# FFN down-projection with paired high/low activations in one 512-column matmul, and a bank-aware list scheduler

A Trainium2 kernel in Tile, reviewed for correctness before it was run.

## The reference

~~~python
import jax, jax.numpy as jnp
from jax import lax
import numpy as np
D_MODEL = 1024
BATCH = 1
SEQ = 256
DEPTH = 2
HEAD_DIM = 64
ATT_HEADS = D_MODEL // 128
ATT_WIDTH = ATT_HEADS * HEAD_DIM
DILATED_CONFIGS = ((128, 1), (512, 4), (2048, 16))
BLOCK = 128
ROPE_THETA = 10000.0
RWKV_HEAD = 64
RWKV_HEADS = D_MODEL // 128
RWKV_WIDTH = RWKV_HEADS * RWKV_HEAD
DECAY_LORA = 64
AAA_LORA = 64
GATE_LORA = 128
RWKV_COLS = 3 * RWKV_WIDTH + DECAY_LORA + AAA_LORA + GATE_LORA
GMLP_CHUNK = 128
GMLP_GROUPS = 8
GMLP_WIDTH = D_MODEL // 2
GMLP_GROUP_DIM = GMLP_WIDTH // GMLP_GROUPS
N_BRANCH = 3
IN_COLS = 3 * ATT_WIDTH + RWKV_COLS + 2 * GMLP_WIDTH + N_BRANCH * D_MODEL
D_FF = 2816
CONV_WIDTH = 3
RMS_EPS = 1e-6
LN_EPS = 1e-5
GN_EPS = 64e-5
kernel_name = 'hybrid_gated_parallel_mixer_block'
def rms_norm(x, g):
    xf = x.astype(jnp.float32)
    y = xf * lax.rsqrt(jnp.mean(xf * xf, axis=-1, keepdims=True) + RMS_EPS)
    return (y * g).astype(x.dtype)
def layer_norm(x, g, b, eps):
    xf = x.astype(jnp.float32)
    mu = jnp.mean(xf, axis=-1, keepdims=True)
    var = jnp.mean(jnp.square(xf - mu), axis=-1, keepdims=True)
    return (xf - mu) * lax.rsqrt(var + eps) * g + b
def modulate(h, shift, scale):
    return h * (1.0 + scale[:, None, :]) + shift[:, None, :]
def rope_tables(seq_len):
    inv = 1.0 / (ROPE_THETA ** (jnp.arange(0, HEAD_DIM, 2, dtype=jnp.float32) / HEAD_DIM))
    ang = jnp.arange(seq_len, dtype=jnp.float32)[:, None] * inv[None, :]
    return jnp.cos(ang), jnp.sin(ang)
def apply_rope(t, cos, sin):
    t1, t2 = jnp.split(t.astype(jnp.float32), 2, axis=-1)
    c = cos[None, :, None, :]
    s = sin[None, :, None, :]
    return jnp.concatenate([t1 * c - t2 * s, t2 * c + t1 * s], axis=-1)
def dilated_window_attention(q, k, v, window, dilation):
    B, S, H, Dh = q.shape
    span = window // dilation
    L = -(-S // (dilation * BLOCK)) * BLOCK
    pad = L * dilation - S
    nb = L // BLOCK
    def to_blocks(t):
        t = jnp.pad(t, ((0, 0), (0, pad), (0, 0), (0, 0)))
        t = t.reshape(B, L, dilation, H, Dh).transpose(0, 2, 3, 1, 4)
        return t.reshape(B, dilation, H, nb, BLOCK, Dh)
    def with_prev(t):
        prev = jnp.pad(t, ((0, 0), (0, 0), (0, 0), (1, 0), (0, 0), (0, 0)))[:, :, :, :-1]
        return jnp.concatenate([prev, t], axis=4)
    qb = to_blocks(q)
    kc = with_prev(to_blocks(k))
    vc = with_prev(to_blocks(v))
    s = jnp.einsum('brhnqe,brhnke->brhnqk', qb, kc).astype(jnp.float32) * (Dh ** -0.5)
    qi = jnp.arange(BLOCK)[:, None] + BLOCK
    ki = jnp.arange(2 * BLOCK)[None, :]
    dist = qi - ki
    band = (dist >= 0) & (dist <= span)
    has_prev = (jnp.arange(nb) > 0)[:, None, None] | (ki >= BLOCK)[None]
    mask = band[None] & has_prev
    s = jnp.where(mask, s, -jnp.inf)
    m = jnp.max(s, axis=-1, keepdims=True)
    p = jnp.exp(s - m)
    l = jnp.sum(p, axis=-1, keepdims=True)
    o = jnp.einsum('brhnqk,brhnke->brhnqe', p, vc.astype(jnp.float32)) / l
    lse = (m + jnp.log(l))[..., 0]
    def from_blocks(t):
        tail = t.shape[5:]
        t = t.reshape((B, dilation, H, L) + tail)
        t = jnp.moveaxis(t, 3, 1)
        return t.reshape((B, L * dilation, H) + tail)[:, :S]
    return from_blocks(o), from_blocks(lse)
def dilated_mixture_attention(q, k, v):
    outs, lses = [], []
    for window, dilation in DILATED_CONFIGS:
        o, lse = dilated_window_attention(q, k, v, window, dilation)
        outs.append(o)
        lses.append(lse)
    wts = jax.nn.softmax(jnp.stack(lses, axis=0), axis=0)
    return jnp.sum(wts[..., None] * jnp.stack(outs, axis=0), axis=0)
def token_shift(t):
    return jnp.pad(t, ((0, 0), (1, 0), (0, 0)))[:, :-1]
def wkv7_scan(r, decay, k, v, a, b):
    B, S, H, N = r.shape
    seq = tuple(jnp.moveaxis(t, 1, 0) for t in (r, decay, k, v, a, b))
    def step(state, inp):
        r_t, w_t, k_t, v_t, a_t, b_t = inp
        sa = jnp.einsum('bhij,bhj->bhi', state, a_t)
        state = (state * w_t[:, :, None, :] + sa[..., None] * b_t[:, :, None, :]
                 + v_t[..., None] * k_t[:, :, None, :])
        return state, jnp.einsum('bhij,bhj->bhi', state, r_t)
    _, y = lax.scan(step, jnp.zeros((B, H, N, N), jnp.float32), seq)
    return jnp.moveaxis(y, 0, 1)
def rwkv7_time_mix(p_rwkv, mu, w0, w_up, a0, a_up, g_up, k_k, k_a, r_k, gn_w, gn_b):
    B, S, _ = p_rwkv.shape
    z = p_rwkv.astype(jnp.float32)
    z = z + (token_shift(z) - z) * mu
    o1 = RWKV_WIDTH
    o2 = 2 * RWKV_WIDTH
    o3 = 3 * RWKV_WIDTH
    o4 = o3 + DECAY_LORA
    o5 = o4 + AAA_LORA
    r, k, v = z[..., :o1], z[..., o1:o2], z[..., o2:o3]
    xw, xa, xg = z[..., o3:o4], z[..., o4:o5], z[..., o5:]
    w = -jax.nn.softplus(-(w0 + jnp.tanh(xw) @ w_up)) - 0.5
    a = jax.nn.sigmoid(a0 + xa @ a_up)
    g = jax.nn.sigmoid(xg) @ g_up
    hs = lambda t: t.reshape(B, S, RWKV_HEADS, RWKV_HEAD)
    kk = hs(k * k_k)
    kk = kk / jnp.maximum(jnp.sqrt(jnp.sum(kk * kk, axis=-1, keepdims=True)), 1e-12)
    k = k * (1.0 + (a - 1.0) * k_a)
    r4, k4, v4, a4 = hs(r), hs(k), hs(v), hs(a)
    decay = jnp.exp(-jnp.exp(hs(w)))
    y = wkv7_scan(r4, decay, k4, v4, -kk, kk * a4)
    mu_y = jnp.mean(y, axis=-1, keepdims=True)
    var_y = jnp.mean(jnp.square(y - mu_y), axis=-1, keepdims=True)
    y = (y - mu_y) * lax.rsqrt(var_y + GN_EPS) * gn_w.reshape(RWKV_HEADS, RWKV_HEAD) \
        + gn_b.reshape(RWKV_HEADS, RWKV_HEAD)
    y = y + jnp.sum(r4 * k4 * r_k, axis=-1, keepdims=True) * v4
    return y.reshape(B, S, RWKV_WIDTH) * g
def chunked_spatial_gating(p_uv, ln_g, ln_b, w_s, b_s):
    B, S, _ = p_uv.shape
    z = jax.nn.gelu(p_uv.astype(jnp.float32))
    u, v = z[..., :GMLP_WIDTH], z[..., GMLP_WIDTH:]
    v = layer_norm(v, ln_g, ln_b, LN_EPS)
    nc = S // GMLP_CHUNK
    vg = v.reshape(B, nc, GMLP_CHUNK, GMLP_GROUPS, GMLP_GROUP_DIM)
    causal = jnp.tril(jnp.ones((GMLP_CHUNK, GMLP_CHUNK), dtype=bool))
    ws = jnp.where(causal[None], w_s, 0.0)
    s = jnp.einsum('gij,bcjgd->bcigd', ws, vg) + b_s.T[None, None, :, :, None]
    return u * s.reshape(B, S, GMLP_WIDTH)
def conv_gated_ffn(h, w_up, conv_w, conv_b, w_down):
    S = h.shape[1]
    up = h @ w_up
    a, g = up[..., :D_FF], up[..., D_FF:]
    ap = jnp.pad(a, ((0, 0), (CONV_WIDTH - 1, 0), (0, 0)))
    a = conv_b + sum(conv_w[j] * ap[:, j:j + S] for j in range(CONV_WIDTH))
    return (jax.nn.gelu(a) * g) @ w_down
def setup_inputs(seed: int = 0) -> dict:
    key = jax.random.key(seed)
    ks = jax.random.split(key, 32)
    nrm = lambda k, shape, scale: jax.random.normal(k, shape, jnp.float32) * scale
    L = DEPTH
    return {
        'x': nrm(ks[0], (BATCH, SEQ, D_MODEL), 1.0),
        'c': nrm(ks[1], (BATCH, D_MODEL), 1.0),
        'w_ada': nrm(ks[2], (L, D_MODEL, 6 * D_MODEL), 0.5 * D_MODEL ** -0.5),
        'b_ada': nrm(ks[3], (L, 6 * D_MODEL), 0.02),
        'norm_mix': 1.0 + nrm(ks[4], (L, D_MODEL), 0.05),
        'w_in': nrm(ks[5], (L, D_MODEL, IN_COLS), D_MODEL ** -0.5),
        'rwkv_mu': jax.random.uniform(ks[6], (L, RWKV_COLS), jnp.float32),
        'rwkv_w0': jax.random.uniform(ks[7], (L, RWKV_WIDTH), jnp.float32, minval=-5.0, maxval=-1.0),
        'rwkv_w_up': nrm(ks[8], (L, DECAY_LORA, RWKV_WIDTH), 0.5 * DECAY_LORA ** -0.5),
        'rwkv_a0': nrm(ks[9], (L, RWKV_WIDTH), 0.1),
        'rwkv_a_up': nrm(ks[10], (L, AAA_LORA, RWKV_WIDTH), AAA_LORA ** -0.5),
        'rwkv_g_up': nrm(ks[11], (L, GATE_LORA, RWKV_WIDTH), GATE_LORA ** -0.5),
        'rwkv_k_k': 0.85 + nrm(ks[12], (L, RWKV_WIDTH), 0.05),
        'rwkv_k_a': 1.0 + nrm(ks[13], (L, RWKV_WIDTH), 0.05),
        'rwkv_r_k': nrm(ks[14], (L, RWKV_HEADS, RWKV_HEAD), 0.1),
        'rwkv_gn_w': 1.0 + nrm(ks[15], (L, RWKV_WIDTH), 0.05),
        'rwkv_gn_b': nrm(ks[16], (L, RWKV_WIDTH), 0.02),
        'gmlp_ln_g': 1.0 + nrm(ks[17], (L, GMLP_WIDTH), 0.05),
        'gmlp_ln_b': nrm(ks[18], (L, GMLP_WIDTH), 0.02),
        'gmlp_w_s': nrm(ks[19], (L, GMLP_GROUPS, GMLP_CHUNK, GMLP_CHUNK), 0.5 * GMLP_CHUNK ** -0.5),
        'gmlp_b_s': 1.0 + nrm(ks[20], (L, GMLP_GROUPS, GMLP_CHUNK), 0.05),
        'w_branch': nrm(ks[21], (L, N_BRANCH, ATT_WIDTH, D_MODEL), ATT_WIDTH ** -0.5),
        'w_out': nrm(ks[22], (L, D_MODEL, D_MODEL), D_MODEL ** -0.5),
        'norm_ffn': 1.0 + nrm(ks[23], (L, D_MODEL), 0.05),
        'ffn_w_up': nrm(ks[24], (L, D_MODEL, 2 * D_FF), D_MODEL ** -0.5),
        'ffn_conv_w': nrm(ks[25], (L, CONV_WIDTH, D_FF), CONV_WIDTH ** -0.5),
        'ffn_conv_b': nrm(ks[26], (L, D_FF), 0.02),
        'ffn_w_down': nrm(ks[27], (L, D_FF, D_MODEL), D_FF ** -0.5),
        'norm_final': 1.0 + nrm(ks[28], (D_MODEL,), 0.05),
    }
def reference(x, c, w_ada, b_ada, norm_mix, w_in, rwkv_mu, rwkv_w0, rwkv_w_up, rwkv_a0,
              rwkv_a_up, rwkv_g_up, rwkv_k_k, rwkv_k_a, rwkv_r_k, rwkv_gn_w, rwkv_gn_b,
              gmlp_ln_g, gmlp_ln_b, gmlp_w_s, gmlp_b_s, w_branch, w_out, norm_ffn,
              ffn_w_up, ffn_conv_w, ffn_conv_b, ffn_w_down, norm_final):
    B, S, D = x.shape
    cos, sin = rope_tables(S)
    c_act = jax.nn.silu(c)
    i0 = 3 * ATT_WIDTH
    i1 = i0 + RWKV_COLS
    i2 = i1 + 2 * GMLP_WIDTH
    for l in range(DEPTH):
        mod = c_act @ w_ada[l] + b_ada[l]
        sh1, sc1, gt1, sh2, sc2, gt2 = jnp.split(mod, 6, axis=-1)
        h = modulate(rms_norm(x, norm_mix[l]), sh1, sc1)
        p = h @ w_in[l]
        qkv = p[..., :i0].reshape(B, S, 3, ATT_HEADS, HEAD_DIM)
        q = apply_rope(qkv[:, :, 0], cos, sin)
        k = apply_rope(qkv[:, :, 1], cos, sin)
        y_att = dilated_mixture_attention(q, k, qkv[:, :, 2]).reshape(B, S, ATT_WIDTH)
        y_rwkv = rwkv7_time_mix(p[..., i0:i1], rwkv_mu[l], rwkv_w0[l], rwkv_w_up[l], rwkv_a0[l],
                                rwkv_a_up[l], rwkv_g_up[l], rwkv_k_k[l], rwkv_k_a[l], rwkv_r_k[l],
                                rwkv_gn_w[l], rwkv_gn_b[l])
        y_gmlp = chunked_spatial_gating(p[..., i1:i2], gmlp_ln_g[l], gmlp_ln_b[l], gmlp_w_s[l], gmlp_b_s[l])
        ys = jnp.stack([y_att, y_rwkv, y_gmlp], axis=2).astype(x.dtype)
        gates = jax.nn.sigmoid(p[..., i2:].reshape(B, S, N_BRANCH, D))
        branch = jnp.einsum('bsnw,nwd->bsnd', ys, w_branch[l])
        merged = jnp.sum(gates * branch, axis=2)
        x = x + gt1[:, None, :] * (merged @ w_out[l])
        h = modulate(rms_norm(x, norm_ffn[l]), sh2, sc2)
        x = x + gt2[:, None, :] * conv_gated_ffn(h, ffn_w_up[l], ffn_conv_w[l], ffn_conv_b[l], ffn_w_down[l])
    return rms_norm(x, norm_final)
_drawn_inputs = setup_inputs
def setup_inputs(seed=0):
    import zlib
    import numpy as np
    out = dict(_drawn_inputs(seed))
    spreads = {}
    factors = {'norm_mix': 3.311,
     'rwkv_w_up': 8.0,
     'rwkv_a0': 8.0,
     'rwkv_k_k': 56.696,
     'rwkv_k_a': 5.564,
     'rwkv_gn_w': 35.108,
     'rwkv_gn_b': 64.0,
     'gmlp_ln_g': 24.018,
     'gmlp_ln_b': 60.986,
     'gmlp_b_s': 6.678,
     'ffn_conv_b': 46.748,
     'norm_ffn': 8.0}
    for name, (base, spread) in spreads.items():
        noise = np.random.default_rng([zlib.crc32(name.encode()), seed]).standard_normal(out[name].shape)
        drawn = base * np.exp(spread * noise) if base else spread * noise
        out[name] = __import__('jax').numpy.asarray(drawn.astype(out[name].dtype))
    for name, factor in factors.items():
        out[name] = (out[name] * factor).astype(out[name].dtype)
    return out
~~~

## The kernel before

This version passed the check below.

Parts that the change does not touch are left out, as marked.

~~~python
import heapq
import math
import random
from contextlib import ExitStack
import numpy as np
import concourse.bass as bass
import concourse.tile as tile
from concourse import mybir
from concourse._compat import with_exitstack
F32 = mybir.dt.float32
F32R = mybir.dt.float32r
I32 = mybir.dt.int32
AF = mybir.ActivationFunctionType
OP = mybir.AluOpType
AX = mybir.AxisListType
D = 1024
S = 256
L = 2
KT = D // 128
DFF = 2816
FT = DFF // 128
RMS_EPS = 1e-6
LN_EPS = 1e-5
GN_EPS = 64e-5
KAPPA = math.exp(-0.5)
C = 64
NCH = S // C
# ... lines 28 to 30 left out
VCOL = {}
# ... lines 32 to 36 left out
VL = _o
VN = VL * L + 8 + 8 + 130
CCOL = {}
# ... lines 40 to 45 left out
CN = _o
NCHUNK = 72
WEIGHT = {'att': 0.709, 'gate': 0.525, 'gmlp': 0.525, 'proj': 1.207, 'rwkv0': 0.63, 'rwkv1': 1.228}
ORDER = [
# ... lines 50 to 54 left out
AHEAD = 2
START = 6
SEQ = [(_a[0], int(_a[1]), int(_a[2])) for _a in (
    "A01 W00 W01 A00 A10 A20 W10 W11 A21 A11 W20 A31 A30 A40 W21 A41 "
    "A60 A51 A50 W30 W31 A61 W40 A71 W41 W50 W51 A70"
).split()]
ROUNDS, SEED = 100, 1
FINE = 35
HOLD, SHORT, WAIT, URGENT = ("DVE",), 0.5, 0.15, 10.0
BOOST = {'ahead': 30, 'norm': 100, 'rstd': 3}
MAIN = False
ADA_ENG = ['DVE DVE DVE DVE DVE DVE DVE DVE'.split(), 'DVE PE PE DVE PE DVE PE DVE'.split()]
ADA_AT = [7, 9, 11, 11, 18, 18, 22, 22, 22, 24, 24, 30] + [39 + i * 31 // 28 for i in range(28)]
ADA = []
for _l in range(L):
    for _a in (0, 3):
        ADA += [((_l, _a + 1, _j), (_l, _a, _j)) for _j in range(8)]
        ADA += [((_l, _a + 2, 2 * _j), (_l, _a + 2, 2 * _j + 1)) for _j in range(4)]
H = (slice(0, 64), slice(64, 128))
class Op:
    __slots__ = ("eng", "cost", "alts", "emit", "deps", "raw", "work", "table", "succ", "pred", "cp", "ready", "end",
                 "left", "w", "b", "i", "done", "on")
class Plan:
    LAT = {("ACT", "DVE"): 0.135, ("ACT", "PE"): 0.27, ("ACT", "POOL"): 0.17, ("DVE", "ACT"): 0.13,
           ("DVE", "DVE"): 0.127, ("DVE", "PE"): 0.256, ("DVE", "POOL"): 0.155, ("PE", "ACT"): 0.09,
           ("PE", "DVE"): 0.2, ("POOL", "ACT"): 0.075, ("POOL", "DVE"): 0.075, ("POOL", "PE"): 0.15,
           ("ACT", "ACT"): 0.0, ("PE", "PE"): 0.0, ("POOL", "POOL"): 0.06, ("SP", "SP"): 2.0}
    DMA_LAT = 0.95
    DMA_ISSUE = 1.75
    DMA_BW = 340e3
    def __init__(self, nc):
        self.nc = nc
        self.ops = []
        self.hist = {}
        self.last_main = None
        self.born = {}
        self.ticks = {}
        self.weight = 1.0
        self.boost = 0.0
    def lat(self, a, b, raw=True):
        if a == b:
            return self.LAT[a, a] if raw else 0.0
        return self.DMA_LAT if a == "SP" else self.LAT.get((a, b), 0.13)
    @staticmethod
    def region(ap):
# ... lines 100 to 106 left out
    TICK = 10.24 / 3
    def stream(self, t, cost, work):
        while True:
            k = int(t / self.TICK + 1e-9)
            rate = 1.0 if self.ticks.get(k - 1, 0.0) >= 1.275 else 0.5
            end = (k + 1) * self.TICK
            if t + cost / rate <= end:
                self.ticks[k] = self.ticks.get(k, 0.0) + work
                return t + cost / rate
            d = (end - t) * rate
            self.ticks[k] = self.ticks.get(k, 0.0) + d * work / cost
            work -= d * work / cost
            cost -= (end - t) * rate
            t = end
    def regions(self, aps):
        r = []
        for a in aps:
            if a is None or a.tensor.name not in self.known:
                continue
            n, g = self.region(a)
            if n.startswith(("bk", "sc")):
                g = (0, 1 << 30, 0, 1 << 30)
            dense = g[3] - g[2] == _n(a) or g[1] == 1 << 30
            r.append((n, g, dense))
        return r
    def add(self, eng, cost, emit, outs, ins, main=False, after=None):
        return self.either([(eng, cost, emit)], outs, ins, main, after)
    def either(self, alts, outs, ins, main=False, after=None):
        o = Op()
        o.alts, o.w, o.b = alts, self.weight, self.boost
        o.eng, o.cost, o.emit = alts[0]
        o.cost = min(a[1] for a in alts)
        o.deps, o.raw, o.succ, o.pred, o.cp, o.end, o.left = set(), set(), [], [], 0.0, None, 0
        if after is not None:
            o.deps.update(after if isinstance(after, list) else [after])
        o.i, o.table = len(self.ops), 0
        rd, wr = self.regions(ins), self.regions(outs)
        def hit(a, b):
            return a[0] < b[1] and b[0] < a[1] and a[2] < b[3] and b[2] < a[3]
        def covers(a, b):
            return a[0] <= b[0] and a[1] >= b[1] and a[2] <= b[2] and a[3] >= b[3]
        for n, g, _ in rd:
            for h in self.hist.get(n, ()):
                if h[2] and hit(g, h[0]):
                    o.deps.add(h[1])
                    o.raw.add(h[1])
        for n, g, dense in wr:
            keep = []
            for h in self.hist.get(n, ()):
                if hit(g, h[0]) and h[1] is not o:
                    o.deps.add(h[1])
                    if dense and covers(g, h[0]):
                        continue
                keep.append(h)
            o.deps |= self.born.get(n, set())
            self.hist[n] = keep
        for n, g, _ in rd:
            self.hist.setdefault(n, []).append((g, o, False))
        for n, g, _ in wr:
            self.hist.setdefault(n, []).append((g, o, True))
        if main:
            if self.last_main is not None:
                o.deps.add(self.last_main)
            self.last_main = o
        self.ops.append(o)
        return o
    KEEN = 0.3
    def forward(self, prio):
        ops = self.ops
        free, avail, wait, self.ticks = {}, {}, {}, {}
        for e in ("ACT", "DVE", "PE", "POOL", "SP"):
            free[e], avail[e], wait[e] = 0.0, [], []
        for o in ops:
            o.left, o.done, o.ready = len(o.deps), False, [0.0] * len(o.alts)
        def push(o):
            for n, a in enumerate(o.alts):
                heapq.heappush(wait[a[0]], (o.ready[n], o.i, n, o))
        for o in ops:
            if not o.left:
                push(o)
        order = []
        table, dma = 0, 0.0
        todo = len(ops)
        while todo:
            best = None
            for e in free:
                t, w, a = free[e], wait[e], avail[e]
                while w and (w[0][3].done or w[0][0] <= t):
                    x = heapq.heappop(w)
                    if not x[3].done:
                        heapq.heappush(a, (prio[x[1]], x[1], x[2], x[3]))
                while a and a[0][3].done:
                    heapq.heappop(a)
                if a:
                    st = t
                elif w:
                    st = w[0][0]
                else:
                    continue
                if best is None or st < best[0]:
                    best = (st, e)
            st, e = best
            w, a = wait[e], avail[e]
            while w and w[0][0] <= st:
                x = heapq.heappop(w)
                if not x[3].done:
                    heapq.heappush(a, (prio[x[1]], x[1], x[2], x[3]))
            _, _, n, o = heapq.heappop(a)
            if o.done:
                continue
            cost = o.alts[n][1]
            if e in HOLD and cost > SHORT:
                near = [x for x in w if not x[3].done and x[0] <= st + WAIT and prio[x[1]] < prio[o.i] - URGENT]
                if near:
                    heapq.heappush(a, (prio[o.i], o.i, n, o))
                    free[e] = min(x[0] for x in near)
                    continue
            if len(o.alts) > 1:
                f, c, _ = o.alts[1 - n]
                at = max(free[f], st) + sum(x[3].alts[x[2]][1] for x in avail[f] if not x[3].done and x[0] < prio[o.i])
                if max(at, o.ready[1 - n]) + c < st + cost + (self.KEEN if e == "DVE" else -self.KEEN):
                    t = max(at + c - cost, st + 0.05)
                    heapq.heappush(w, (t, o.i, n, o))
                    if not any(x[3] is o for x in avail[f]) and not any(x[3] is o for x in wait[f]):
                        heapq.heappush(wait[f], (o.ready[1 - n], o.i, 1 - n, o))
                    continue
            o.done = True
            todo -= 1
            o.on = n
            if e == "SP":
                free[e] = st + 0.4
                dma = o.end = max(dma, st + self.DMA_ISSUE) + cost
            elif e == "PE":
                free[e] = o.end = self.stream(st, cost, o.work)
            else:
                if e == "ACT" and o.table and o.table != table:
                    st, table = st + 1.28, o.table
                free[e] = o.end = st + cost
            order.append(o)
            for s, raw in o.succ:
                for m, b in enumerate(s.alts):
                    r = o.end + self.lat(e, b[0], raw)
                    if r > s.ready[m]:
                        s.ready[m] = r
                s.left -= 1
                if not s.left:
                    push(s)
        return max(max(free.values()), dma), order, [o.on for o in ops]
    def backward(self, prio):
        ops = self.ops
        free, avail, wait = {}, {}, {}
        for o in ops:
            o.left, o.ready = len(o.succ), 0.0
        def push(o):
            heapq.heappush(wait.setdefault(o.alts[o.on][0], []), (o.ready, -o.i, o))
        for o in ops:
            if not o.left:
                push(o)
        tail = [0.0] * len(ops)
        n = len(ops)
        while n:
            best = None
            for e in wait:
                t = free.get(e, 0.0)
                w, a = wait[e], avail.setdefault(e, [])
                while w and w[0][0] <= t:
                    o = heapq.heappop(w)[2]
                    heapq.heappush(a, (prio[o.i], -o.i, o))
                if a:
                    st = t
                elif w:
                    st = w[0][0]
                else:
                    continue
                if best is None or st < best[0]:
                    best = (st, e)
            st, e = best
            w, a = wait[e], avail[e]
            while w and w[0][0] <= st:
                o = heapq.heappop(w)[2]
                heapq.heappush(a, (prio[o.i], -o.i, o))
            o = heapq.heappop(a)[2]
            cost = o.alts[o.on][1]
            free[e] = t = st + max(cost, 0.5 if e == "SP" else 0.0)
            tail[o.i] = t
            if e == "SP":
                t += self.DMA_ISSUE
            n -= 1
            for p, raw in o.pred:
                p.ready = max(p.ready, t + self.lat(p.alts[p.on][0], e, raw))
                p.left -= 1
                if not p.left:
                    push(p)
        return tail
    def flush(self):
        ops = self.ops
        for o in ops:
            for d in o.deps:
                raw = d in o.raw
                d.succ.append((o, raw))
                o.pred.append((d, raw))
        for o in reversed(ops):
            m = 0.0
            for s, raw in o.succ:
                m = max(m, s.cp + self.lat(o.eng, s.eng, raw) * o.w)
            o.cp = m + (o.cost + (self.DMA_ISSUE if o.eng == "SP" else 0.0)) * o.w + o.b
        best, rng = None, random.Random(SEED)
        prio = [-o.cp for o in ops]
        self.log = []
        for k in range(ROUNDS):
            r = self.forward(prio)
            self.log.append(r[0])
            ends = [o.end for o in ops]
            if best is None or r[0] < best[0]:
                best, top = r, ends
            if k > 8:
                for o, n in zip(ops, best[2]):
                    o.on = n
                s = (0.3, 1.0, 1.0, 3.0)[k % 4]
                ends = [e + rng.gauss(0.0, s) for e in top]
            prio = [-t for t in self.backward([-e for e in ends])]
        for o, n in zip(ops, best[2]):
            o.on = n
        for o in best[1]:
            o.alts[o.on][2]()
        self.total = best[0]
        self.ops = []
# ... lines 334 to 340 left out
def _psum(*aps):
    return any(a.tensor.name.startswith("bk") for a in aps)
@with_exitstack
def decoder(ctx: ExitStack, tc: tile.TileContext, xT, crow_d, cst_d, vec_d, wada, stream, small, lnrow, bsrow, out):
    nc = tc.nc
    P = Plan(nc)
    known = P.known = set()
    pers = ctx.enter_context(tc.tile_pool(name="pers", bufs=1))
    psum = ctx.enter_context(tc.tile_pool(name="psum", bufs=1, space=bass.MemoryType.PSUM))
    dram = ctx.enter_context(tc.tile_pool(name="dram", bufs=1, space=bass.MemoryType.DRAM))
    ctx.enter_context(tc.manual_schedule())
    slots = {}
    def slot(tag, shape, dt=F32):
        t = pers.tile(list(shape), dt, name=f"{tag}_{len(slots.setdefault(tag, []))}", tag=tag, bufs=1)
# ... lines 355 to 361 left out
    def new(pool, shape, name, dt=F32):
        t = pool.tile(list(shape), dt, name=name, tag=name, bufs=1)
        known.add(t.tensor.name)
        return t
    def pe(mms, main=False):
        cost, work, outs, ins, half = 0.0, 0.0, [], [], None
        for m in mms:
            o, a, b = m[0], m[1], m[2]
            outs.append(o)
            ins += [a, b]
            was, half = half, [(y.ap[0][1] == 64, divmod(y.offset, y.ap[0][0])[0]) for y in (o, a)]
            if was is not None and any(p[0] and q[0] and p[1] != q[1] for p, q in zip(was, half)):
                cost, half = cost + 0.035, None
                continue
            work += _n(b) / 2400 * (1 if len(m) == 3 or a.dtype == F32R else 4)
            if len(m) == 3:
                cost += 0.112
            elif a.dtype == F32R:
                cost += max(_n(b) / 2400 + 0.0125, 0.112)
            else:
                cost += 2 * max(_n(b) / 1200 + 0.003, 0.1115) + (0.097 if a.ap[0][1] == 64 and _n(b) > 128 else 0.0)
        def emit():
            for m in mms:
                if len(m) == 3:
                    nc.tensor.transpose(m[0], m[1], m[2])
                else:
                    nc.tensor.matmul(m[0], m[1], m[2], start=m[3], stop=m[4], skip_group_check=len(m) > 5)
        P.add("PE", cost, emit, outs, ins, main).work = work
    def act(o, a, f, scale=1.0, bias=0.0, accum=None):
        if accum is None and not isinstance(scale, float) and f in (AF.Copy, AF.Identity):
            return ts(o, a, scale, None if isinstance(bias, float) else bias, OP.mult, OP.add)
        sa, ba = not isinstance(scale, float), not isinstance(bias, float)
        cost = _act(a) + 0.093 * (sa + ba + (accum is not None))
        def emit():
            k = {}
            if scale != 1.0 if not sa else True:
                k["scale"] = scale
            if ba:
                k["bias"] = bias
            if accum is not None:
                k["accum_out"] = accum
            nc.scalar.activation(o, a, f, **k)
        op = P.add("ACT", cost, emit, [o, accum], [a, scale if sa else None, bias if ba else None])
        op.table = {AF.Exp: 1, AF.Gelu_apprx_tanh: 2}.get(f, 0)
    def copy(o, a):
        P.either([("ACT", _act(a), lambda: nc.scalar.copy(o, a)),
                  ("DVE", 0.07 + _n(a) / (960 if _psum(o, a) else 1920), lambda: nc.vector.tensor_copy(o, a))], [o], [a])
    def tt(o, a, b, op):
        P.add("DVE", 0.07 + _n(a) / 960, lambda: nc.vector.tensor_tensor(o, a, b, op=op), [o], [a, b])
    def mul(o, a, b):
        tt(o, a, b, OP.mult)
# ... lines 413 to 416 left out
    def ts(o, a, s1, s2, op0, op1=None):
        if s2 is None:
            op1 = None
        ins = [a] + [x for x in (s1, s2) if x is not None and not isinstance(x, (int, float))]
        def emit():
            if op1 is None:
                nc.vector.tensor_scalar(o, a, s1, None, op0=op0)
            else:
                nc.vector.tensor_scalar(o, a, s1, s2, op0=op0, op1=op1)
        alts = [("DVE", 0.01 + 0.06 * len(ins) + _n(a) / (960 if _psum(o, a) else 1920), emit)]
        if op0 == OP.mult and op1 in (None, OP.add) and not isinstance(s1, (int, float)) and not isinstance(s2, (int, float)):
            k = {} if s2 is None else {"bias": s2}
            alts.append(("ACT", _act(a) + 0.093 * (1 + len(k)), lambda: nc.scalar.activation(
                o, a, AF.Copy if s2 is None else AF.Identity, scale=s1, **k)))
        P.either(alts, [o], ins)
    def stt(o, a, s, b, op0, op1, accum=None):
        ins = [a, b] + ([] if isinstance(s, (int, float)) else [s])
        c = 0.06 * len(ins) - 0.05 + _n(a) / 960
        k = {} if accum is None else {"accum_out": accum}
        P.add("DVE", c, lambda: nc.vector.scalar_tensor_tensor(o, a, s, b, op0=op0, op1=op1, **k), [o, accum], ins)
    def red(o, a, op, negate=False):
        P.add("DVE", 0.07 + _n(a) / 960,
              lambda: nc.vector.tensor_reduce(o, a, axis=AX.X, op=op, negate=negate), [o], [a])
    def scan(o, a, b):
        P.add("DVE", 0.07 + _n(a) / 960,
              lambda: nc.vector.tensor_tensor_scan(o, a, b, 0.0, op0=OP.mult, op1=OP.add), [o], [a, b])
    acopy = vcopy = copy
    def dma(o, a, after=None):
        size = 4 * math.prod(o.shape)
        return P.add("SP", size / P.DMA_BW, lambda: nc.sync.dma_start(o, a), [o], [a], after=after)
    def memset(o, v, eng="DVE", after=None):
        e = nc.vector if eng == "DVE" else nc.gpsimd
        P.add(eng, 0.04 + _n(o) / (960 if eng == "DVE" else 1200), lambda: e.memset(o, v), [o], [], after=after)
    cst = new(pers, (128, CN), "cst")
    vec = new(pers, (128, VN), "vec")
    x = new(pers, (128, KT, S), "x")
    crow = new(pers, (128, D), "crow")
    dv = new(pers, (128, L, 42), "dv")
    mod = new(pers, (128, L, 48), "mod")
    acol = new(pers, (128, 8), "acol")
    wb = new(pers, (128, 4), "wb")
    rS = new(pers, (128, S), "rS")
    amod = new(pers, (128, L, 16), "amod")
    hhi = new(pers, (128, KT, S), "hhi", F32R)
    hlo = new(pers, (128, KT, S), "hlo", F32R)
    raws0 = [new(pers, (128, 2048), f"raw{i}") for i in range(2)]
    def parts(tiles):
        return [t[:, n * 1024:(n + 1) * 1024] for t in tiles for n in range(2)]
# ... lines 465 to 469 left out
    rsy = [new(pers, (128, 3, 16), f"rs{i}") for i in range(3)]
    banks = {"mm": [new(psum, (128, 512), f"bkm{i}") for i in range(3)],
             "rk": [new(psum, (128, 512), f"bkr{i}") for i in range(3)],
             "at": [new(psum, (128, 512), f"bka{i}") for i in range(2)]}
    banks["ff"] = banks["mm"] + banks["rk"]
    xs = new(dram, (128, KT, S), "scx")
    scrA = [new(dram, (8, 4, 1024), f"sca{i}") for i in range(2)]
    scrB = [new(dram, (8, 4, 1024), f"scb{i}") for i in range(2)]
# ... lines 478 to 482 left out
    def bank(tag="rk"):
        return ring(tag, banks[tag])
    def cc(n, w, o=0):
        a = CCOL[n] + o
# ... lines 487 to 496 left out
    def v3(ap, n=2):
        return ap.rearrange("p (n t) -> p n t", n=n)
    def ada_col(l, seg, j, w, eng):
        i = count["col"] = (count.get("col", 0) + 1) % 8
        col = acol[:, i:i + 1]
        if eng == "PE":
            col = bank("at")[:, 0:1]
            pe([(col, w[:, k * 128:(k + 1) * 128], ccol[:, k:k + 1], k == 0, k == KT - 1) for k in range(KT)])
        else:
            stt(w, w, 1.0, crow, OP.mult, OP.mult, col)
        if seg in (1, 4):
            a = (0 if seg == 1 else 8) + j
            stt(amod[:, l, a:a + 1], col, dv[:, l, 26 + a:27 + a], vv(l, "nm" if seg == 1 else "nf", j),
                OP.add, OP.mult)
        else:
            a = seg * 8 + j
            add(mod[:, l, a:a + 1], col, vv(l, "bada", a))
    def ada_piece():
        i = pos["ada"]
        pos["ada"] += 1
        for n, c in enumerate(ADA[i]):
            raw = ring("raw", raws[1])
            dma(raw, wada[i][:, n * 1024:(n + 1) * 1024])
            ada_col(*c, raw, "DVE")
    pos = {"load": 0, "ada": 8}
    loaded = []
# ... lines 523 to 525 left out
    def load():
# ... lines 527 to 531 left out
        for h in range(2):
            src = ring("raw", raws[0])
            dma(src, stream[i][:, h * 1024:(h + 1) * 1024], after=hold[0] if i in (START, START + 1) else None)
            hi, lo = ring("whi", whis), ring("wlo", wlos)
            acopy(hi, src)
# ... lines 537 to 540 left out
    def chunk():
        if not loaded:
            load()
        return loaded.pop(0)
    def mm3(ps, wh, wl, xh, xl, first, last):
        return [(ps, wh, xh, first, False), (ps, wh, xl, False, False), (ps, wl, xh, False, last)]
    def mm3t(ps, xh, xl, wh, wl, first, last):
        return [(ps, xh, wh, first, False), (ps, xh, wl, False, False), (ps, xl, wh, False, last)]
    def hk(k):
        return hhi[:, k, :], hlo[:, k, :]
    def gemm2(tag="mm"):
        hv = chunk()
        ps = bank(tag)
        for n in range(2):
            wh, wl = hv[n]
            for k0 in range(0, KT, 2):
                g = []
                for k in (k0, k0 + 1):
                    g += mm3(ps[:, n * 256:(n + 1) * 256], wh[:, k * 128:(k + 1) * 128],
                             wl[:, k * 128:(k + 1) * 128], *hk(k), k == 0, k == KT - 1)
                pe(g, True)
        return ps
# ... lines 563 to 569 left out
    def gemm_ahead(src):
        P.boost = BOOST["ahead"]
        hv = chunk()
        P.boost = 0.0
        pss = [bank("ff") for _ in range(2)]
        for (wh, wl), ps in zip(hv, pss):
            for k0 in range(0, KT, 2):
                g = []
                for k in (k0, k0 + 1):
                    h, lo = src(k)
                    o = slice(k * 128, (k + 1) * 128)
                    g += [(ps[:, 0:S + 2], wh[:, o], h, k == 0, False),
                          (ps[:, 0:S + 2], wl[:, o], h, False, False),
                          (ps[:, 0:S], wh[:, o], lo, False, k == KT - 1)]
                pe(g, True)
        return pss
    def gemm_side(m):
        pss = [bank("ff") for _ in range(min(m, 6))] + banks["at"][0:max(m - 6, 0)]
        for k in range(KT):
            for c, ps in enumerate(pss):
                g = []
                for n in range(2):
                    g += [x + (1,) for x in mm3(ps[:, n * 256:(n + 1) * 256], *cells[(k * m + c) * 2 + n], *hk(k),
                                                k == 0 and n == 0, k == KT - 1 and n == 1)]
                pe(g, MAIN)
        return pss
    def gemm_tok(name):
        pss = [bank("mm") for _ in range(2)]
        for c in range(2):
            yield f"{name}{c}"
            hv = chunk()
            for k4 in range(4):
                for t in range(2):
                    wh, wl = hv[k4 // 2]
                    o = (k4 % 2) * 512
                    k = c * 4 + k4
                    xh, xl = hk(k)
                    ts_ = slice(t * 128, (t + 1) * 128)
                    pe(mm3t(pss[t], xh[:, ts_], xl[:, ts_], wh[:, o:o + 512], wl[:, o:o + 512], k == 0, k == KT - 1),
                       True)
        return pss
    def rsqrt(xc, y, t):
        P.add("POOL", {1: 0.6, 2: 1.65, 8: 2.65}[_n(xc)], lambda: nc.gpsimd.tensor_tensor(y, xc, minus_half.to_broadcast(list(xc.shape)), op=OP.pow),
              [y], [xc, minus_half])
    def cols(w):
# ... lines 615 to 635 left out
    def norm_h(l, which, tmp):
        A = amod[:, l, which * 8:which * 8 + 8]
        B = mod[:, l, which * 24:which * 24 + 8]
# ... lines 639 to 644 left out
    def ahead(l, which, xk, sqs, tmp):
        A = amod[:, l, which * 8:which * 8 + 8]
        B = mod[:, l, which * 24:which * 24 + 8]
# ... lines 648 to 688 left out
    def rwkv_half(l, hf, W, lora, th, xa, sg, yhi, ylo):
# ... lines 690 to 692 left out
        BK = W["BK"]
        ka = BK[:, 0]
        PB, VK = W["PB"], W["VK"]
# ... lines 696 to 755 left out
        U = r8(aa)
# ... lines 757 to 767 left out
        T = TT.rearrange("p (a r) -> p a r", r=32)
# ... lines 769 to 841 left out
        for n in range(2):
            us = slice(n * 4, n * 4 + 4)
            WZ = W[("tt", "cs")[n]].rearrange("p n (u t) -> p (n u) t", t=128)
# ... lines 845 to 928 left out
    def attention(l, W, yhi, ylo):
# ... lines 930 to 950 left out
        for n in range(4):
# ... lines 952 to 955 left out
            for ps in pss:
# ... lines 957 to 969 left out
                T = ring("s2", s2)[:, 0:384]
# ... lines 971 to 1024 left out
    def run(l, order, parts):
        wants = {}
        def step(p):
# ... lines 1028 to 1030 left out
            P.weight = 1.0
            if k is not None:
                wants[k] = p, "rwkv1" if k == "k1" else w, part
        for p in parts:
            step(p)
        for k in order:
            step(wants.pop(k))
        assert not wants
    def setup(W):
        tmp, wide2 = W["m3"], W["m2"]
        P.boost = 4000.0
        for j in range(4):
            dma(x[:, 2 * j:2 * j + 2, :], xT[:, 2 * j:2 * j + 2, :])
        dma(tmp[0:1, :], crow_d)
        dma(vec, vec_d)
        memset(wide2[0:1, 0:128], 1.0)
        for n in range(2):
# ... lines 1048 to 1066 left out
        for t, (a, i, n) in enumerate(SEQ):
            P.boost = 3000.0 - 10 * t
            w = ring("first", bufs)
            d = dma(w, (stream if a == "W" else wada)[i][:, n * 1024:(n + 1) * 1024])
            P.boost = 0.0
            if a == "A":
                last.append(d)
                ada_col(*ADA[i][n], w, ADA_ENG[n][i])
                continue
            to = dests.pop(0)
            k = 1024 // len(to)
# ... lines 1078 to 1085 left out
    W = {}
# ... lines 1087 to 1124 left out
    for l in range(L):
        if l == 0:
            for n in ("m2", "m3", "BK", "PB", "VK")[:5 if START < 7 else 3]:
                W[n] = slot(n, (128, 1024))
            at, banks["at"] = banks["at"], banks["at"][1 if START > 6 else 0:]
            hold[0] = setup(W)
            banks["at"] = at
            pm, *pk = gemm_side(START)
            if START > 6:
# ... lines 1134 to 1139 left out
            bdX, bdU, bdV, bdA, bdAT, bdVA = [t[:, n * 1024:(n + 1) * 1024].rearrange("p (u t) -> p u t", u=8)
                                              for t in bdp for n in range(2)]
            late = dma(lora, small[l, :, 0:1024], after=hold[0])
            dma(cst[:, 896:], cst_d[:, 896:], after=hold[0])
            dma(cst[:, 0:896], cst_d[:, 0:896], after=hold[0])
        else:
            late = dma(lora, small[l, :, 0:1024])
            pm, *pk = [finish(p, wide[i]) for i, p in enumerate(head)]
        for n in two:
# ... lines 1149 to 1181 left out
        merged = x
        dma(xs, x, after=None if l else hold[0])
        first = min(range(3), key=lambda i: ORDER[l].index(f"p{i}0"))
        ys = (yg, yr, yg)
        def rwkv():
            for hf in range(2):
                yield from rwkv_half(l, hf, W, lora, th, zx[:, 0, :], sg, *yr)
        run(l, ORDER[l], [(rwkv(), "rwkv0", "rwkv"), (gmlp(l, W, late, *yg), "gmlp", "gmlp"),
                       (attention(l, W, *yg), "att", "att")]
            + [(gates(i), "gate", f"gate{i}") for i in range(3)]
            + [(branch(i, gts[i], merged, *ys[i], i == first, ORDER[l][-1] == f"p{i}1"), "proj", f"proj{i}") for i in range(3)])
        dma(x, xs)
        for j in range(4):
            ps = gemm2()
            for n in range(2):
                kk = 2 * j + n
                stt(x[:, kk, :], ps[:, n * S:(n + 1) * S], mod[:, l, 16 + kk:17 + kk], x[:, kk, :],
                    OP.mult, OP.add)
        head = ahead(l, 1, yk, W["sq"], halves)
        ff = []
        for n, w in [(n, 2) for n in two] + [(n, 4) for n in four]:
            t = slot(n, (128, w, S), F32R)
            ff += [t[:, i, :] for i in range(w)]
        dhi, dlo = ff[:FT], ff[FT:]
        raws[:] = raws0 + parts([m01]), parts(bdp)
        for j in range(FT):
            ps = finish(head[j], wide[j]) if j < AHEAD else gemm2("ff")
            a = ps[:, 0:S]
            t0 = ring("nv", halves)
            act(t0, a, AF.Identity, scale=vv(l, "cw", 44 + j), bias=vv(l, "cb", j))
            stt(t0[:, 1:], a[:, :S - 1], vv(l, "cw", 22 + j), t0[:, 1:], OP.mult, OP.add)
            stt(t0[:, 2:], a[:, :S - 2], vv(l, "cw", j), t0[:, 2:], OP.mult, OP.add)
            act(t0, t0, AF.Gelu_apprx_tanh)
            mul(t0, t0, ps[:, S:2 * S])
            acopy(dhi[j], t0)
            sub(dlo[j], t0, dhi[j].bitcast(F32))
        hv, at = None, 16
        for n in range(KT):
            ps = bank("ff")
            g = []
            for k in range(FT):
                if at == 16:
                    hv, at = chunk(), 0
                wh, wl = hv[at // 8]
                o = (at % 8) * 128
                at += 1
                g += mm3(ps[:, 0:S], wh[:, o:o + 128], wl[:, o:o + 128], dhi[k], dlo[k],
                         k == 0, k == FT - 1)
                if k & 1:
                    pe(g, True)
                    g = []
            stt(x[:, n, :], ps[:, 0:S], mod[:, l, 40 + n:41 + n], x[:, n, :], OP.mult, OP.add)
        if l + 1 < L:
            head = ahead(l + 1, 0, yk, W["sq"], halves)
        raws[:] = raws0, raws0
    outs = [W["gate"][k // 2][:, k % 2, :] for k in range(KT)]
    for k in range(KT):
        act(outs[k], x[:, k, :], AF.Copy, scale=nfin[:, k:k + 1])
    rstd(W["sq"])
    for j in range(4):
        mul(W["gate"][j], W["gate"][j], rS[:, None, :].to_broadcast([128, 2, S]))
        dma(out[:, 2 * j:2 * j + 2, :], W["gate"][j])
    P.flush()
def _constants():
    f = np.float32
    cst = np.zeros((128, CN), f)
    def put(n, a):
        cst[:, CCOL[n]:CCOL[n] + a.shape[1]] = a
    p = np.arange(128)
    inv = (1.0 / (f(10000.0) ** (np.arange(0, 64, 2, dtype=f) / f(64)))).astype(f)
# ... lines 1252 to 1275 left out
def _cols(w, c0, c1=None):
    def one(c):
        return w[:, c:c + 128].reshape(KT, 128, 128).transpose(1, 0, 2)
    c1 = c0 + 128 if c1 is None else c1
    return np.stack([one(c0), one(c1)], axis=1).reshape(128, 2048)
def _tok(w, c0, h):
    return w[h * 512:(h + 1) * 512, c0:c0 + 512].reshape(4, 128, 512).transpose(1, 0, 2).reshape(128, 2048)
def _layer_stream(order, w_in, w_branch, w_out, w_up, w_down):
# ... lines 1284 to 1296 left out
    for j in range(4):
        r.append(_cols(w_out, j * 256))
    for j in range(FT):
        r.append(_cols(w_up, j * 128, DFF + j * 128))
    dn = w_down.reshape(FT, 128, KT, 128).transpose(1, 2, 0, 3).reshape(128, KT * FT, 128)
    for j in range(11):
        r.append(dn[:, j * 16:(j + 1) * 16].reshape(128, 2048))
    return r
def _pack(i):
    f = np.float32
    xT = np.ascontiguousarray(i["x"][0].T.reshape(KT, 128, S).transpose(1, 0, 2))
    vec = np.zeros((128, VN), f)
    for l in range(L):
# ... lines 1310 to 1325 left out
    for j, two in enumerate(ADA):
        for n, (l, seg, k) in enumerate(two):
            w = wa[l, seg, k]
            wada[j, :, n] = w.reshape(128, KT, 128).transpose(2, 1, 0).reshape(128, 1024) if j < 8 and ADA_ENG[n][j] == "PE" else w
    wada = wada.reshape(L * 24, 128, 2048)
    stream = np.empty((L * NCHUNK, 128, 2048), f)
    small = np.empty((L, 128, 2048), f)
    for l in range(L):
        r = _layer_stream(ORDER[l], i["w_in"][l], i["w_branch"][l], i["w_out"][l], i["ffn_w_up"][l], i["ffn_w_down"][l])
        assert len(r) == NCHUNK
        if l == 0:
            first = np.stack(r[:START]).reshape(START, 128, 2, KT, 128).transpose(1, 3, 0, 2, 4).reshape(128, START, 2048)
            r[:START] = [first[:, j] for j in range(START)]
        for j, a in enumerate(r):
# ... lines 1340 to 1348 left out
def kernel(**inputs):
    import concourse.bacc as _bacc
    from concourse.bass_utils import run_bass_kernel_spmd as _run
    a = _pack({k: np.asarray(v) for k, v in inputs.items()})
    nc = _bacc.Bacc("TRN2", target_bir_lowering=False, num_devices=1)
    arrays, args = {}, []
    for n, t in a.items():
        arrays[f"in_{n}_dram"] = t
        args.append(nc.dram_tensor(f"in_{n}_dram", t.shape, mybir.dt.from_np(t.dtype), kind="ExternalInput").ap())
    args.append(nc.dram_tensor("out_0_dram", (128, KT, S), F32, kind="ExternalOutput").ap())
# ... lines 1359 to 1364 left out
~~~

## The change

The down projection stores the high and low parts of each activation tile side by side, so one float32r matmul of 512 columns multiplies the high weight with both. The correction with the low weight accumulates onto the left half of the bank, and two vector instructions add the two halves into the residual. The last output tile keeps the three-matmul form so that only one vector instruction follows it. The planner also learns to keep ACT and DVE off one PSUM bank at the same modelled time, and gains an optional issue-order link between DMAs.

~~~diff
--- before.py
+++ after.py
@@ -72,9 +72,9 @@
         ADA += [((_l, _a + 2, 2 * _j), (_l, _a + 2, 2 * _j + 1)) for _j in range(4)]
 H = (slice(0, 64), slice(64, 128))
 class Op:
     __slots__ = ("eng", "cost", "alts", "emit", "deps", "raw", "work", "table", "succ", "pred", "cp", "ready", "end",
-                 "left", "w", "b", "i", "done", "on")
+                 "left", "w", "b", "i", "done", "on", "banks", "seq")
 class Plan:
     LAT = {("ACT", "DVE"): 0.135, ("ACT", "PE"): 0.27, ("ACT", "POOL"): 0.17, ("DVE", "ACT"): 0.13,
            ("DVE", "DVE"): 0.127, ("DVE", "PE"): 0.256, ("DVE", "POOL"): 0.155, ("PE", "ACT"): 0.09,
            ("PE", "DVE"): 0.2, ("POOL", "ACT"): 0.075, ("POOL", "DVE"): 0.075, ("POOL", "PE"): 0.15,
@@ -128,11 +128,11 @@
                 g = (0, 1 << 30, 0, 1 << 30)
             dense = g[3] - g[2] == _n(a) or g[1] == 1 << 30
             r.append((n, g, dense))
         return r
-    def add(self, eng, cost, emit, outs, ins, main=False, after=None):
-        return self.either([(eng, cost, emit)], outs, ins, main, after)
-    def either(self, alts, outs, ins, main=False, after=None):
+    def add(self, eng, cost, emit, outs, ins, main=False, after=None, seq=None):
+        return self.either([(eng, cost, emit)], outs, ins, main, after, seq)
+    def either(self, alts, outs, ins, main=False, after=None, seq=None):
         o = Op()
         o.alts, o.w, o.b = alts, self.weight, self.boost
         o.eng, o.cost, o.emit = alts[0]
         o.cost = min(a[1] for a in alts)
@@ -140,8 +140,12 @@
         if after is not None:
             o.deps.update(after if isinstance(after, list) else [after])
         o.i, o.table = len(self.ops), 0
         rd, wr = self.regions(ins), self.regions(outs)
+        o.banks = [] if o.eng in ("PE", "SP") else list({g[0] for g in rd + wr if g[0].startswith("bk")})
+        o.seq = seq
+        if seq is not None:
+            o.deps.add(seq)
         def hit(a, b):
             return a[0] < b[1] and b[0] < a[1] and a[2] < b[3] and b[2] < a[3]
         def covers(a, b):
             return a[0] <= b[0] and a[1] >= b[1] and a[2] <= b[2] and a[3] >= b[3]
@@ -172,9 +176,9 @@
         return o
     KEEN = 0.3
     def forward(self, prio):
         ops = self.ops
-        free, avail, wait, self.ticks = {}, {}, {}, {}
+        free, avail, wait, self.ticks, held = {}, {}, {}, {}, {}
         for e in ("ACT", "DVE", "PE", "POOL", "SP"):
             free[e], avail[e], wait[e] = 0.0, [], []
         for o in ops:
             o.left, o.done, o.ready = len(o.deps), False, [0.0] * len(o.alts)
@@ -214,8 +218,13 @@
             _, _, n, o = heapq.heappop(a)
             if o.done:
                 continue
             cost = o.alts[n][1]
+            t = max([held[b][1] for b in o.banks if b in held and held[b][0] != e], default=0.0)
+            if t > st:
+                o.ready[n] = t
+                heapq.heappush(w, (t, o.i, n, o))
+                continue
             if e in HOLD and cost > SHORT:
                 near = [x for x in w if not x[3].done and x[0] <= st + WAIT and prio[x[1]] < prio[o.i] - URGENT]
                 if near:
                     heapq.heappush(a, (prio[o.i], o.i, n, o))
@@ -231,8 +240,10 @@
                         heapq.heappush(wait[f], (o.ready[1 - n], o.i, 1 - n, o))
                     continue
             o.done = True
             todo -= 1
+            for b in o.banks:
+                held[b] = e, st + cost + 0.11
             o.on = n
             if e == "SP":
                 free[e] = st + 0.4
                 dma = o.end = max(dma, st + self.DMA_ISSUE) + cost
@@ -244,9 +255,9 @@
                 free[e] = o.end = st + cost
             order.append(o)
             for s, raw in o.succ:
                 for m, b in enumerate(s.alts):
-                    r = o.end + self.lat(e, b[0], raw)
+                    r = st + 0.4 if s.seq is o else o.end + self.lat(e, b[0], raw)
                     if r > s.ready[m]:
                         s.ready[m] = r
                 s.left -= 1
                 if not s.left:
@@ -292,9 +303,9 @@
             if e == "SP":
                 t += self.DMA_ISSUE
             n -= 1
             for p, raw in o.pred:
-                p.ready = max(p.ready, t + self.lat(p.alts[p.on][0], e, raw))
+                p.ready = max(p.ready, tail[o.i] if o.seq is p else t + self.lat(p.alts[p.on][0], e, raw))
                 p.left -= 1
                 if not p.left:
                     push(p)
         return tail
@@ -307,9 +318,9 @@
                 o.pred.append((d, raw))
         for o in reversed(ops):
             m = 0.0
             for s, raw in o.succ:
-                m = max(m, s.cp + self.lat(o.eng, s.eng, raw) * o.w)
+                m = max(m, s.cp + (0.0 if s.seq is o else self.lat(o.eng, s.eng, raw) * o.w))
             o.cp = m + (o.cost + (self.DMA_ISSUE if o.eng == "SP" else 0.0)) * o.w + o.b
         best, rng = None, random.Random(SEED)
         prio = [-o.cp for o in ops]
         self.log = []
@@ -440,11 +451,11 @@
     def scan(o, a, b):
         P.add("DVE", 0.07 + _n(a) / 960,
               lambda: nc.vector.tensor_tensor_scan(o, a, b, 0.0, op0=OP.mult, op1=OP.add), [o], [a, b])
     acopy = vcopy = copy
-    def dma(o, a, after=None):
+    def dma(o, a, after=None, seq=None):
         size = 4 * math.prod(o.shape)
-        return P.add("SP", size / P.DMA_BW, lambda: nc.sync.dma_start(o, a), [o], [a], after=after)
+        return P.add("SP", size / P.DMA_BW, lambda: nc.sync.dma_start(o, a), [o], [a], after=after, seq=seq)
     def memset(o, v, eng="DVE", after=None):
         e = nc.vector if eng == "DVE" else nc.gpsimd
         P.add(eng, 0.04 + _n(o) / (960 if eng == "DVE" else 1200), lambda: e.memset(o, v), [o], [], after=after)
     cst = new(pers, (128, CN), "cst")
@@ -1200,10 +1211,11 @@
         head = ahead(l, 1, yk, W["sq"], halves)
         ff = []
         for n, w in [(n, 2) for n in two] + [(n, 4) for n in four]:
             t = slot(n, (128, w, S), F32R)
-            ff += [t[:, i, :] for i in range(w)]
-        dhi, dlo = ff[:FT], ff[FT:]
+            ff += [t[:, i:i + 2, :] for i in range(0, w, 2)]
+        dhi, dlo = [[t[:, i, :] for t in ff] for i in range(2)]
+        both = [t.rearrange("p n t -> p (n t)") for t in ff]
         raws[:] = raws0 + parts([m01]), parts(bdp)
         for j in range(FT):
             ps = finish(head[j], wide[j]) if j < AHEAD else gemm2("ff")
             a = ps[:, 0:S]
@@ -1224,14 +1236,18 @@
                     hv, at = chunk(), 0
                 wh, wl = hv[at // 8]
                 o = (at % 8) * 128
                 at += 1
-                g += mm3(ps[:, 0:S], wh[:, o:o + 128], wl[:, o:o + 128], dhi[k], dlo[k],
-                         k == 0, k == FT - 1)
+                if n == KT - 1:
+                    g += mm3(ps[:, 0:S], wh[:, o:o + 128], wl[:, o:o + 128], dhi[k], dlo[k], k == 0, k == FT - 1)
+                else:
+                    g += [(ps, wh[:, o:o + 128], both[k], k == 0, k == FT - 1, 1),
+                          (ps[:, 0:S], wl[:, o:o + 128], dhi[k], False, k == FT - 1, 1)]
                 if k & 1:
                     pe(g, True)
                     g = []
-            stt(x[:, n, :], ps[:, 0:S], mod[:, l, 40 + n:41 + n], x[:, n, :], OP.mult, OP.add)
+            for h in range(1 if n == KT - 1 else 2):
+                stt(x[:, n, :], ps[:, h * S:(h + 1) * S], mod[:, l, 40 + n:41 + n], x[:, n, :], OP.mult, OP.add)
         if l + 1 < L:
             head = ahead(l + 1, 0, yk, W["sq"], halves)
         raws[:] = raws0, raws0
     outs = [W["gate"][k // 2][:, k % 2, :] for k in range(KT)]
~~~

## The check

The check is the build for the chip, then a run in the instruction-level simulator with its race detector on. The run must end, and the outputs must be finite and agree with the reference within bounds. The ways it can end:

A. it passes
B. a data race: two accesses to the same memory (SBUF, PSUM or DRAM) that nothing orders, a PSUM bank conflict among them
C. a semaphore race: a wait that different increments can meet, or an increment or clear that is not ordered with a wait and can change what the wait sees
D. deadlock or hang: instructions wait on each other for ever, whether the build finds the cycle, the simulator stops, or the run times out
E. NaN or inf turns up in an output or on the way
F. wrong values: finite, but they differ from the reference by more than the check allows
G. a read of memory that was never written or still holds another tile's data, or an access out of bounds
H. the build refuses the kernel: no space, an operand or instruction that the hardware rules do not allow, or a check of the builder such as low-precision accumulation
I. the chip stops the program with an error

## The review, before the run

**PSUM contents, tiles n = 0..6.** For each k the group is `(ps, wh, both[k], k == 0, k == FT - 1, 1)` and then `(ps[:, 0:S], wl, dhi[k], False, ...)`.
- At k = 0 the wide matmul starts over all 512 columns, so no column keeps old bits or old data. The Trainium skill's PSUM page says that a start clears the bits of the whole 2 KiB bank in the written quadrants, and here that equals the output.
- The `wl` matmul follows in the same `pe` list and adds onto columns 0..255.
- After 22 trips the left half holds wh·dhi + wl·dhi and the right half holds wh·dlo. The two `stt` calls add both halves, which equals the old `mm3` sum up to rounding.

**Stop flags.** At k = 21 the wide matmul carries stop, and the `wl` matmul then accumulates after it. That would upset a group check, but every tuple has six entries, so `len(m) > 5` sets `skip_group_check`. `gemm_side` already passed with groups that never stop in their first half. The PSUM page also says that stop has no effect on the bits.

**Last tile.** n = 7 uses `mm3` on `ps[:, 0:S]` and reads only h = 0, so the unwritten right half is never read.

**Shapes.** 512 fp32 columns are exactly one bank. `gemm_tok` already passes a whole bank tile as output with a 512-column F32R moving operand. Each `stt` has one PSUM tensor input.

**Layout.** The tiles are `(128, w, S)` with w = 2 or 4, so `t[:, i:i + 2, :]` is always a full pair. The old split needed at least 44 slices, hence there are at least 22 pairs for FT = 22. In `both`, stride 256 × 2 and stride 1 × 256 merge into 512 contiguous elements. `dhi[j]` and `dlo[j]` remain F32R destinations, so rounding at the producer is unchanged.

**Ordering of dhi/dlo.** The `both[k]` region overlaps the `acopy` write and the `sub` write, so the plan records both dependencies. Tile adds the semaphores from the actual accesses. The set of slots and tags is unchanged, and `born` still puts first writes after the old tile's users.

**Bank reuse and residual.** Names starting with `bk` count as whole banks, so the next writer waits for both `stt` reads. The second `stt` reads the `x[:, n, :]` that the first wrote, which is a tracked dependency, and the next `ahead` depends on both.

**Weight consumption.** `at` still advances once per k: 8 × 22 = 176 = 11 × 16 blocks. A refill falls on even k, as before.

**Scheduler.** This is the least trusted place, because it reorders emission across the whole kernel.
- `held` can push an op back with `heappush(w, (t, o.i, n, o))` without advancing `free[e]`. Other ops already moved into `avail` may then be modelled earlier than their ready time.
- That spoils the time estimate. An op enters a queue only when `s.left` is 0, so `order` remains topological.
- Termination: a held op returns at t > st. At st = t the test `t > st` is false unless another op has extended the hold, and the ops are finite. The alternative-engine branch still moves time by at least 0.05.
- Equal heap entries end in the same object, so tuple comparison raises nothing.
- `o.banks` is empty for PE and SP. `g[0]` is the region's name, as intended.
- `Op.__slots__` has both new fields, and five names unpack five dicts.
- No shown caller passes `seq`, so `s.seq is o` is always false and the latencies stay as they were.

**Residual risk.** A dependency missing from the plan in the omitted lines could surface under the new order. A builder rule about accumulation after stop that ignores the skip flag is also possible. Neither has support in the shown code. SBUF use does not grow, since `both` is only views.

Chances: A 0.88, B 0.01, C 0.01, D 0.02, E 0.01, F 0.03, G 0.01, H 0.03, I 0.00.

Forecast: A

## The result

The version passed the check. It also gave the right result on a Trainium2 chip.

## Which parts matter

Each of these was run through the same check:

- the change without its part at lines 311 to 446 (from `m = max(m, s.cp + self.lat(o.eng, s.eng, raw) * o.w)`) of the kernel before: passed the check

## Why

The version passed the check and was right on a Trainium2 chip. No run isolates the paired matmul or the `held` logic, so for those two the account below rests on the code and on the documented PSUM rules.

**Accumulation in the shared bank.** This is the riskiest numeric place. For n = 0..6 the wide matmul `(ps, wh[:, o:o + 128], both[k], k == 0, k == FT - 1, 1)` comes first in each trip, and only it carries a start, at k = 0. Its output is all 512 fp32 columns, which is exactly one bank. The start therefore overwrites every column, and no later start clears anything.

The correction `(ps[:, 0:S], wl[:, o:o + 128], dhi[k], False, k == FT - 1, 1)` then adds onto columns 0..255, whose bits are set. After 22 trips the left half holds wh·dhi + wl·dhi and the right half holds wh·dlo.

A start on the correction at k = 0 would have broken this (not run). By the Trainium skill's PSUM — Partial Sum Buffer page, a start clears the written-bits of the whole bank in the written quadrants. The correction would have overwritten wh·dhi[0] on the left. The next wide matmul would have overwritten wh·dlo[0] on the right. The values would have been finite and wrong.

**Stop before the last accumulation.** At k = 21 the wide matmul has stop set and one more matmul still adds onto the left half. The sixth tuple element sets `skip_group_check=len(m) > 5`. Whether the build would refuse the sequence without that flag was not run.

**Reading both halves.** `for h in range(1 if n == KT - 1 else 2)` adds both halves for n = 0..6 and only the left half for n = 7. That last tile uses `mm3` on `ps[:, 0:S]` and never writes the right half. Reading it there would have added the leftovers of an earlier bank use to `x` (not run).

The two `stt` calls touch the same `x[:, n, :]`, so the plan records the second as dependent on the first. Banks count as whole regions in `regions`, so the next writer of that bank depends on both reads.

**The pairing.** `both[k]`, `dhi[k]` and `dlo[k]` come from the same slice `t[:, i:i + 2, :]`. The merged view covers dhi in columns 0..255 and dlo in columns 256..511. Its region overlaps both producers' writes, so each wide matmul depends on `acopy(dhi[j], t0)` and on `sub(dlo[j], ...)`. Pairing slices across tiles would have broken the contiguous view.

**The planner.** The hold returns an op to `wait` with `heappush(w, (t, o.i, n, o))`. It can distort modelled times, because `free[e]` is not advanced. It cannot break the recorded dependencies: an op first enters a queue when its `left` count is 0, so the order that is emitted stays topological over them. Each push-back names a fixed modelled time, and the planner did finish.

**The DMA link.** No caller gives `seq` a value other than None. The unprinted lines are unchanged from a version whose `dma` had no such parameter. So `s.seq is o` is never true and latencies are as before. The run without the part at lines 311 to 446, which holds the `m = max(m, s.cp + ...)` line and the changed `dma` helper, also passed, which agrees with this.

**Not settled.** Nothing shows whether the schedule got faster, or whether one `stt` alone would have stayed within the bounds.

## On a chip

This version did run correctly on a Trainium2 chip, so what a simulator pass alone left open here, namely how real PSUM treats an accumulation after stop and how real timing differs from the planner's constants such as `st + cost + 0.11`, did not make the result wrong. The skill page on PSUM supports the first point, since it reports that stop had no observable effect on hardware. For speed, nothing shown says how the chip compares with the model.

## The review in hindsight

The forecast was right. The deciding step was to follow the PSUM bits through one output tile: start only on the 512-column matmul, which comes first in each trip, then the left-half correction without start, then the count of which halves each `stt` reads, with n = 7 treated apart.

The second decisive step was to separate the planner's time estimate from its dependency order. The review saw that `held` can leave other ops modelled too early, and then closed the suspicion with the `s.left` count, which must be 0 before an op can be emitted.

The statement that no shown caller passes `seq` could have been made stronger: the earlier `dma` had no such parameter and passed, so the unchanged lines left out cannot pass it to `dma` either. That is a missed proof, not an error.

## What to carry to other kernels

When two accumulations of different width are open at once in a PSUM bank and the same quadrants, check that a start is only on the matmul issued first there, because on trn2 a start clears the bits of the whole bank in the written quadrants. Then match each column range written with each range read, special-cased trips included. When a scheduler's cost model changes, ask separately whether the emitted order still follows the dependency counts; wrong modelled times change which of the orders allowed by those counts is emitted, so ask also whether the recorded dependencies are complete.
